# A change to a kernel

A Trainium2 kernel in raw Bass. Each change is traced through the code before it is run; then its result is given, and at the end why.

## The inputs

From the reference program:

~~~python
D_MODEL = 1024
BATCH = 1
SEQ = 1024
DEPTH = 1
DEC_BATCH = 8
DEC_SEQ = 1
PAST_LEN = 2048
PAGE_SIZE = 128
HEAD_DIM = 64
N_HEADS = D_MODEL // HEAD_DIM
NSA_HEADS = N_HEADS // 2
RET_HEADS = N_HEADS - NSA_HEADS
KV_GROUPS = 2
HPG = NSA_HEADS // KV_GROUPS
CMP_BLK = 32
CMP_STRIDE = 16
CMP_HID = 4 * HEAD_DIM
SEL_BLK = 64
SEL_TOPN = 16
WINDOW = 512
Q_BLK = 128
RET_CHUNK = 128
D_FF = ((8 * D_MODEL + 3 * 256 - 1) // (3 * 256)) * 256
NSA_W = NSA_HEADS * HEAD_DIM
KV_W = KV_GROUPS * HEAD_DIM
GATE_W = NSA_HEADS * 3
RET_W = RET_HEADS * HEAD_DIM
IN_COLS = NSA_W + 6 * KV_W + GATE_W + 4 * RET_W
SPLITS = [NSA_W, NSA_W + 6 * KV_W, NSA_W + 6 * KV_W + GATE_W,
          NSA_W + 6 * KV_W + GATE_W + RET_W, NSA_W + 6 * KV_W + GATE_W + 2 * RET_W,
          NSA_W + 6 * KV_W + GATE_W + 3 * RET_W]
ROPE_THETA = 10000.0
RMS_EPS = 1e-6
kernel_name = 'hybrid_nsa_retention_decode_step'
_drawn_inputs = setup_inputs
def setup_inputs(seed: int = 0) -> dict:
    key = jax.random.key(seed)
    ks = jax.random.split(key, 24)
    n_pages = PAST_LEN // PAGE_SIZE
    n_pool = (DEC_BATCH * n_pages * 5) // 4
    wbuf = min(WINDOW, PAST_LEN)
    f32 = jnp.float32
    def nrm(k, shape, s=1.0):
        return jax.random.normal(k, shape, f32) * s
    page_table = jax.random.permutation(ks[5], n_pool)[: DEC_BATCH * n_pages].reshape(DEC_BATCH, n_pages).astype(jnp.int32)
    return {
        'x_prompt': nrm(ks[0], (BATCH, SEQ, D_MODEL)),
        'x_sample': nrm(ks[1], (DEC_BATCH, DEC_SEQ, D_MODEL)),
        'cache_kv': nrm(ks[2], (DEPTH, n_pool, PAGE_SIZE, 4, KV_GROUPS, HEAD_DIM)),
        'cache_win': nrm(ks[3], (DEPTH, DEC_BATCH, wbuf, 2, KV_GROUPS, HEAD_DIM)),
        'state_ret': nrm(ks[4], (DEPTH, DEC_BATCH, RET_HEADS, HEAD_DIM, HEAD_DIM)),
        'page_table': page_table,
        'ln1': 1.0 + nrm(ks[6], (DEPTH, D_MODEL), 0.02),
        'w_in': nrm(ks[7], (DEPTH, D_MODEL, IN_COLS), D_MODEL ** -0.5),
        'cmp_pos_k': nrm(ks[8], (DEPTH, CMP_BLK, HEAD_DIM), 0.1),
        'cmp_w1_k': nrm(ks[9], (DEPTH, CMP_BLK * HEAD_DIM, CMP_HID), (CMP_BLK * HEAD_DIM) ** -0.5),
        'cmp_w2_k': nrm(ks[10], (DEPTH, CMP_HID, HEAD_DIM), CMP_HID ** -0.5),
        'cmp_pos_v': nrm(ks[11], (DEPTH, CMP_BLK, HEAD_DIM), 0.1),
        'cmp_w1_v': nrm(ks[12], (DEPTH, CMP_BLK * HEAD_DIM, CMP_HID), (CMP_BLK * HEAD_DIM) ** -0.5),
        'cmp_w2_v': nrm(ks[13], (DEPTH, CMP_HID, HEAD_DIM), CMP_HID ** -0.5),
        'w_out': nrm(ks[14], (DEPTH, D_MODEL, D_MODEL), D_MODEL ** -0.5),
        'ln2': 1.0 + nrm(ks[15], (DEPTH, D_MODEL), 0.02),
        'w_gate': nrm(ks[16], (DEPTH, D_MODEL, D_FF), D_MODEL ** -0.5),
        'w_up': nrm(ks[17], (DEPTH, D_MODEL, D_FF), D_MODEL ** -0.5),
        'w_down': nrm(ks[18], (DEPTH, D_FF, D_MODEL), D_FF ** -0.5),
        'ln_f': 1.0 + nrm(ks[19], (D_MODEL,), 0.02),
    }
def setup_inputs(seed=0):
    import zlib
    import numpy as np
    out = dict(_drawn_inputs(seed))
    spreads = {}
    factors = {'cmp_pos_k': 24.172, 'cmp_pos_v': 2.735, 'ln2': 4.082, 'ln_f': 8.03}
    for name, (base, spread) in spreads.items():
        noise = np.random.default_rng([zlib.crc32(name.encode()), seed]).standard_normal(out[name].shape)
        drawn = base * np.exp(spread * noise) if base else spread * noise
        out[name] = __import__('jax').numpy.asarray(drawn.astype(out[name].dtype))
    for name, factor in factors.items():
        out[name] = (out[name] * factor).astype(out[name].dtype)
    return out
~~~

## The kernel

This version passes the check below. Parts that the changes do not touch are left out, as marked.

~~~python
from contextlib import ExitStack
import concourse.bass as bass
import numpy as np
from concourse import mybir
F32 = mybir.dt.float32
F32R = mybir.dt.float32r
BF16 = mybir.dt.bfloat16
I32 = mybir.dt.int32
ALU = mybir.AluOpType
ACT = mybir.ActivationFunctionType
AX = mybir.AxisListType
P = 128
DM = 1024
KT = DM // P
SEQ = 1024
NB_SEQ = 8
# ... lines 17 to 19 left out
HD = 64
NT = 9
TP = SEQ // P
# ... lines 23 to 28 left out
CH = 16
HCH = CH // 2
NEG = -1e30
# ... lines 32 to 34 left out
QW, KVW, GW, RW = 512, 768, 24, 512
KV0 = QW
R0 = QW + KVW + GW
CHUNKS = [("ret", i) for i in range(4)] + ["kv", "win", "q"]
NCH = len(CHUNKS)
WIDTH = [512] * 5 + [256 + GW, 512]
NI = NCH * NT
NRAW = 5
NSLOT = 6
# ... lines 44 to 50 stand in the diff
    lg = np.log((1.0 - 2.0 ** (-5.0 - np.arange(8, dtype=np.float32))).astype(np.float32)).astype(np.float64)
    parts = []
    def put(name, a):
        a = np.asarray(a, np.float64).reshape(P, -1).astype(np.float32)
        CONST[name] = (sum(x.shape[1] for x in parts), a.shape[1])
        parts.append(a)
# ... lines 57 to 66 left out
    put("kdec", np.stack([np.exp((P - 1 - p) * lg[h]) * 0.125 for h in range(8)], 1))
    put("gchunk", np.stack([np.exp(P * lg[2 * hp + (p >= HD)]) for hp in range(4)], 1))
# ... lines 69 to 76 stand in the diff
    return np.ascontiguousarray(np.concatenate(parts, 1))
# ... lines 78 to 82 left out
class Semaphores:
    def __init__(self, nc, ctx):
# ... lines 85 to 95 stand in the diff
    def after(self, instruction):
# ... lines 97 to 99 left out
class Room:
    def __init__(self, arena, start):
        self.arena, self.at = arena, start
    def __call__(self, n):
        v = self.arena[:, self.at:self.at + n]
        self.at += n
        assert self.at <= self.arena.shape[1], self.at
        return v
def rows(t):
    return P if t < TP else NB_SEQ
def place_core(nc, ctx):
    core = ctx.enter_context(nc.sbuf_tensor("core", [P, CORE], F32))
    m = Named()
    m.banks = ctx.enter_context(nc.psum_tensor("banks", [P, 8, 512], F32))
    room = Room(core, 0)
    m.ident = room(P)
    m.lnb = room(DM)
# ... lines 117 to 123 left out
        at, n = CONST[name]
# ... lines 125 to 127 left out
    m.causal, m.edge, m.group = const_of("causal"), const_of("edge"), const_of("group")
# ... lines 129 to 134 left out
        m.cmp_mask = const_of("cmp").rearrange("p (t n) -> p t n", t=TP)
        m.tie = const_of("tie").rearrange("p (j i) -> p j i", j=NRANK)
def place_hidden(nc, ctx, m):
    halves = ctx.enter_context(nc.sbuf_tensor("hidden", [P, 16 * TOK + 16 * 512], F32R))
    room = Room(halves, 0)
# ... lines 140 to 155 left out
    m.state = [a(64) for _ in range(4)]
# ... lines 157 to 183 stand in the diff
    m.cmpg = b(4096).rearrange("p (v g t d) -> p v g t d", v=2, g=2, t=CH)
    sel = b(4096)
    m.selk, m.selv = (sel[:, 2048 * i:2048 * i + 2048].rearrange("p (h t n) -> p h t n", h=2, t=HCH) for i in range(2))
    w1k = b(4096)
    m.w1 = [w.rearrange("p (k n) -> p k n", k=16) for w in (w1k, w1v)]
    m.XT = b(2048).rearrange("p (j g c) -> p j g c", j=8, g=2)
# ... lines 190 to 195 stand in the diff
    x = Room(m.pool, 0)
    m.cmpb = x(4096).rearrange("p (h t n) -> p h t n", h=2, t=HCH)
    m.wink, m.winv = (x(512).rearrange("p (t n) -> p t n", t=4) for _ in range(2))
    m.kwb = x(512)
    m.rrow = x(512)
    m.G = [b(508).rearrange("p (m n) -> p m n", m=2) for i in range(2)]
    m.brow = b(256)
    m.osm = b(128)
    m.cg = m.mixT[:, 1, 0:900].rearrange("p (j i) -> p j i", j=NRANK)
    m.ce = m.mixT[:, 2, 0:900].rearrange("p (j i) -> p j i", j=NRANK)
    x = Room(m.lnb, 0)
    m.kcb, m.vcb = [x(128), x(128)], [x(128), x(128)]
# ... lines 208 to 223 stand in the diff
    m.h2T = [room(8 * TOK).rearrange("p (k t) -> p k t", k=8) for _ in range(2)]
# ... lines 225 to 244 left out
    kind = CHUNKS[n // NT]
    return kind in ("kv", "q") or (kind == "win" and n % NT < TP) or is_ret(n)
def turns_before(n):
    return sum(turns(k) for k in range(n))
# ... lines 249 to 251 left out
    kind, t = CHUNKS[n // NT], n % NT
# ... lines 253 to 258 left out
    return sum(8 if isinstance(kind, tuple) else 2 for kind in CHUNKS[:ch + 1])
# ... lines 260 to 272 left out
def round_to_hi(act, hi, x):
    return act.activation(hi, x, ACT.Copy)
# ... lines 275 to 280 stand in the diff
    steps = range(n0, n1 + 3)
# ... lines 282 to 289 left out
    with nc.Block() as block:
        @block.sync
        def _(sp):
            def load_chunk(ch):
# ... lines 294 to 296 left out
                for k0, k1, dst in ((0, KT - 1, main), (KT - 1, KT, rest)):
                    dst = dst.rearrange("p (k n) -> p k n", k=k1 - k0)
                    if isinstance(kind, tuple):
                        for j in range(4):
                            at = R0 + RW * j + P * kind[1]
                            sp.dma_start(dst[:, :, P * j:P * j + P], io.w_in[:, k0:k1, at:at + P]).then_inc(s["aw_in"], 16)
# ... lines 303 to 315 stand in the diff
                for i in range(2, NT):
                    sp.wait_ge(s["turned"], 2 * i - 2)
# ... lines 318 to 320 left out
            else:
                sp.dma_start(m.cst, io.const[:, P:P + m.cst.shape[1]]).then_inc(s["const_in"], 16)
            for n in range(n0, n1):
                kind, ch, t = CHUNKS[n // NT], n // NT, n % NT
                if t == 1 and ch + 1 < NCH and ch:
# ... lines 326 to 331 stand in the diff
                    sp.wait_ge(s["aw_lo"], KT * NCH)
# ... lines 333 to 336 left out
                sp.wait_ge(s["roped"], n + 1)
# ... lines 338 to 344 left out
                else:
                    src = slot[0:NB_SEQ, :].rearrange("b (j h e) -> b h j e", j=4, h=2)
                    for h2 in range(2):
                        sp.dma_start(io.ret_rows[:, 2 * kind[1] + h2, :, :], src[:, h2, :, :]).then_inc(out, 16)
            if first == 0:
                for hp in range(4):
                    sp.wait_ge(s["state_done"], TP * (hp + 1))
# ... lines 352 to 360 stand in the diff
            def norm(i):
# ... lines 362 to 366 left out
                act.activation(m.small[0:r, 16 + i:17 + i], m.small[0:r, i:i + 1], ACT.Sqrt,
                               bias=m.small[0:r, 64:65], scale=1.0 / DM).then_inc(s["rms_done"], 1)
# ... lines 369 to 431 left out
                    pool.tensor_tensor(y, x, cos, ALU.mult).then_inc(s["cos_done"], 1)
                    if kind in ("kv", "win") and t < TP:
                        dst, at = (m.vsel, 384) if kind == "kv" else (m.vwin, 128)
                        pool.tensor_copy(dst[:, t, :], slot[:, at:at + 128]).then_inc(s["vkept"], 1)
# ... lines 436 to 445 left out
        def _(dve):
# ... lines 447 to 454 left out
            def hidden_lo(i):
                for half in range(2):
                    dve.wait_ge(s["hT_hi"], 2 * i + half + 1)
                    b, (hi, lo) = turned_half(i, half)
                    rest_to_lo(dve, lo, b, hi).then_inc(s["hT_lo"], 1)
            def weights_lo(ch, k):
                dve.wait_ge(s["aw_hi"], KT * ch + k + 1)
                n = WIDTH[ch]
# ... lines 463 to 469 stand in the diff
                own.after(dve.memset(m.qbd, 0.0))
# ... lines 471 to 474 left out
            dve.wait_ge(s["const_in"], 16 if first == 0 else 32)
            for n in steps:
                if n < n1:
                    kind, ch, t = CHUNKS[n // NT], n // NT, n % NT
# ... lines 479 to 502 left out
                        dve.tensor_tensor(out, c, y, ALU.add).then_inc(s["roped"], 1)
                    else:
                        dve.tensor_tensor(x, c, y, ALU.add).then_inc(s["roped"], 1)
# ... lines 506 to 630 left out
def chunks_of(q):
    return (SEQ if q == 0 else PAST) // CH
# ... lines 633 to 643 left out
TURNS = turn_uses()
# ... lines 645 to 667 stand in the diff
    CMP, SEL, WINC = slice(0, 127), slice(127, 2176), slice(2176, 2688)
    SR = m.SR[0:8, :]
    bst = m.bst[0:8, :]
    NR = NB_SEQ * 8
# ... lines 672 to 674 left out
    ro, rk8, prod, qs = (m.rsm[0:NR, HD * j:HD * j + HD] for j in range(4))
# ... lines 676 to 680 left out
    with nc.Block() as block:
        @block.sync
        def _(sp):
            sp.dma_start(m.pages[0:1, :], io.table).then_inc(s["pages_in"], 16)
            for x, done in enumerate(("b_w_first", "b_w_in0")):
                dst, src = (w.rearrange("p (a k) n -> p a k n", a=4)[:, :, 2 * x:2 * x + 2, :] for w in (m.w1[0], io.w1[0]))
                for a in range(4):
                    sp.dma_start(dst[:, a, :, :], src[:, a, :, :]).then_inc(s[done], 16)
            for kv in range(2):
# ... lines 690 to 699 stand in the diff
                    half, at = divmod(pg, NPG // 2)
# ... lines 701 to 704 left out
            def retention_out():
                sp.wait_ge(s["r_o"], 1)
                sp.dma_start(io.ret_out.rearrange("b (h e) -> (b h) e", e=HD), ro).then_inc(s["r_o_out"], 16)
# ... lines 708 to 719 left out
            for step in STEPS_B:
# ... lines 721 to 727 left out
                if 1 <= q <= NB_SEQ:
# ... lines 729 to 731 left out
                    sp.dma_start(m.vcb[q % 2][127:128, :], io.kvs[q - 1:q, 384:512]).then_inc(s["last_values_in"], 16)
                q = step
                if 1 <= q <= NB_SEQ:
                    if q >= 2:
                        sp.wait_ge(s["b_turned"], TURN_AT["s", q - 1, 4] + 1)
                    pages(q, m.selk, 256, 128, "keys_in")
# ... lines 738 to 743 stand in the diff
                page = [pool.value_load(m.pages[0:1, x:x + 1], min_val=0, max_val=NPOOL - 1)
# ... lines 745 to 748 left out
                for pg in range(NPG):
                    half, at = divmod(pg, NPG // 2)
# ... lines 751 to 753 left out
            pool.wait_ge(s["cmp_early"], 16)
# ... lines 755 to 760 stand in the diff
                for kv in range(2 if q <= NB_SEQ else 0):
                    if q:
                        pool.wait_ge(s["cmp_in"], 16 * NPG * q)
                        pool.wait_ge(s["b_turned"], TURN_AT["kv"[kv], q - 1, 3] + 1)
# ... lines 765 to 775 stand in the diff
# ... lines 776 to 798 left out
            def compress(q, kv):
# ... lines 800 to 820 left out
                for i in range(4):
# ... lines 822 to 828 stand in the diff
                            last = pe.matmul(m.banks[:, 2 + mt, 0:2 * nb], m.w1[kv][:, k, P * mt:P * mt + P],
# ... lines 830 to 838 left out
            def compressed(q):
                nb = chunks_of(q) - 1
                pe.wait_ge(s["b_gelu"], 4 * q + 4)
                wait(pe, "pv_kept", q - 2)
# ... lines 843 to 850 stand in the diff
                        last = pe.matmul(m.banks[0:nb, 5, 64 * g:64 * g + 64], m.G[1][:, mt, nb * g:nb * g + nb],
# ... lines 852 to 921 left out
        def _(act):
# ... lines 923 to 960 left out
            for step in STEPS_B:
# ... lines 962 to 991 left out
                if q in SEQS_B:
                    nb = chunks_of(q) - 1
# ... lines 994 to 999 left out
                    if q == 0:
# ... lines 1001 to 1011 stand in the diff
        @block.vector
# ... lines 1013 to 1018 stand in the diff
                dve.tensor_reduce(sums, m.rsq.rearrange("p (t d) -> p t d", d=HD), AX.X, ALU.add
                                  ).then_inc(s["r_sums"], 1)
                dve.wait_ge(s["r_sums"], hp + 1)
            for hp in range(4):
# ... lines 1023 to 1025 left out
                own.after(dve.tensor_tensor(heads_o, heads_o, sums.unsqueeze(2).broadcast_to(heads_o.shape), ALU.mult))
# ... lines 1027 to 1033 stand in the diff
            own.after(dve.tensor_scalar(ro, rv, qk, None, ALU.mult))
# ... lines 1035 to 1047 left out
            dve.scalar_tensor_tensor(out=S0, in0=S0, scalar=m.gone[0:NR, :], in1=S2, op0=ALU.mult,
# ... lines 1049 to 1055 stand in the diff
                if gate is not None:
                    own.after(dve.tensor_tensor(out, total, gate, ALU.mult))
            def keep_keys(q, parts):
                wait(dve, "sc_done", 6 * (q - 1))
                for i in parts:
                    u = TURN_AT["s", q, i]
                    dve.wait_ge(s["b_turned"], u + 1)
# ... lines 1063 to 1125 left out
UNITS = [(t, hh, g, br) for t in range(TP) for hh in range(4) for g in range(2) for br in range(3)]
PER_TILE = 24
# ... lines 1128 to 1130 left out
def key_tiles(u):
    t, _, _, br = UNITS[u]
    return 1 if br == 0 else t + 1 if br == 1 else min(t, 4) + 1
# ... lines 1134 to 1151 left out
        for first in range(0, key_tiles(u), 4):
# ... lines 1153 to 1167 left out
TURNS_C, EVENTS_C = attention_events()
# ... lines 1169 to 1174 left out
def load_w_out(sp, s, m, io, k):
    slot, name = m.slot[k % NSLOT], f"wo_in{k % NSLOT}"
    if k < 4:
        for g in range(2):
            at = 256 * g + HD * k
            sp.dma_start(slot[HD * g:HD * g + HD, :], io.w_out[at:at + HD, :]).then_inc(s[name], 16)
    else:
        sp.dma_start(slot, io.w_out[P * k:P * k + P, :]).then_inc(s[name], 16)
def stage_attention(nc, s, m, io):
    wait = s.wait
    def scores_of(u, n):
# ... lines 1186 to 1192 stand in the diff
        if br == 0:
            return [(0, n, "cmp")]
        edge = [(0, P, "edge")] if br == 2 and t >= 4 else []
        lo = P * len(edge)
        return edge + [(x, min(512 * (x // 512 + 1), n - P), None) for x in ([lo] if lo < n - P else []) +
                       [y for y in (512,) if lo < y < n - P]] + [(n - P, n, "causal")]
    def ends_block(i):
        u, first, n = TURNS_C[i]
        return u % OBLK == OBLK - 1 and first + n == key_tiles(u)
# ... lines 1202 to 1223 stand in the diff
                    last.then_inc(s["c_scores"], 1)
                elif what == "T":
# ... lines 1226 to 1231 left out
                    else:
                        u, first, n = TURNS_C[i]
# ... lines 1234 to 1239 left out
                elif what == "V":
                    u, first, n = TURNS_C[i]
                    t, hh, g, br = UNITS[u]
# ... lines 1243 to 1245 left out
                    for x in range(n):
                        k = first + x + (t + 1 - key_tiles(u) if br == 2 else 0)
                        v = m.vcbP if br == 0 else m.vsel[:, k, :] if br == 1 else m.vwin[:, k, :]
                        last = pe.matmul(m.banks[:, 7, HD * (u % 8):HD * (u % 8) + HD],
                                         m.pts[i % 3][0:w, P * x:P * x + P], v[0:w, 64 * g:64 * g + 64],
                                         start=(first + x == 0), stop=(first + x == key_tiles(u) - 1))
# ... lines 1252 to 1263 stand in the diff
                    wait(act, "c_inverted", UNITS[i][0] - 1)
# ... lines 1265 to 1281 left out
                elif what == "V" and ends_block(i):
# ... lines 1283 to 1285 left out
                    act.activation(m.oraw[b // per % 2][:, OBLK * (b % per):OBLK * (b % per) + OBLK, :],
                                   m.banks[:, 7, :].rearrange("p (u d) -> p u d", u=OBLK),
# ... lines 1288 to 1299 stand in the diff
                                   ).then_inc(s["c_weighted"], 1)
# ... lines 1301 to 1306 stand in the diff
                    n = width(i)
                    out = scores_of(i, n)
                    dve.wait_ge(s["c_scores"], i + 1)
# ... lines 1310 to 1347 left out
def load_ffn_weights(sp, s, m, io, phase, g, r, first=0):
    part, what = divmod(phase, 2)
# ... lines 1350 to 1357 left out
def stage_mix_out(nc, s, m, io):
    wait = s.wait
    with nc.Block() as block:
# ... lines 1361 to 1449 left out
        def _(dve):
            own = Links(dve, s, "own_dve")
# ... lines 1452 to 1458 stand in the diff
                    x = m.xr[i % 2][0:r, :]
# ... lines 1460 to 1477 left out
def stage_feed_forward(nc, s, m, io):
    wait = s.wait
# ... lines 1480 to 1491 left out
            assert not tiles
# ... lines 1493 to 1499 stand in the diff
            load_x(1)
            for phase, n, at, _, _ in ph_pairs:
                first = 1 if phase == 0 else 0
# ... lines 1503 to 1619 left out
        def _(dve):
# ... lines 1621 to 1623 left out
            for phase, n, at, is_e, e_before in ph_pairs:
                with dve.Fori(0, n) as p:
                    if is_e:
                        for q in range(3):
# ... lines 1628 to 1632 left out
                            hi = m.aT[0][:, bass.ds(p, 1), tok[q]].rearrange("p f t -> p (f t)")
                            dve.tensor_copy(hi, m.sg[q]).then_inc(s["a_hi"], 1)
                    else:
                        for r in range(2):
                            for q in range(3):
# ... lines 1638 to 1641 left out
                                    add = dve.tensor_copy(y, b)
# ... lines 1643 to 1649 stand in the diff
                y = m.yT[:, n, lo:hi]
                dve.wait_ge(s["l_mm"], i + 1)
                dve.tensor_tensor(y, m.banks[:, i % 4, 0:hi - lo], y, ALU.add).then_inc(s["y_done"], 1)
# ... lines 1653 to 1669 left out
def build(nc, x_prompt, x_sample, cache_kv, cache_win, state_ret, page_table, ln1, w_in, cmp_pos_k, cmp_w1_k,
          cmp_w2_k, cmp_pos_v, cmp_w1_v, cmp_w2_v, w_out, ln2, w_gate, w_up, w_down, ln_f, const,
          y_prompt, y_sample, kv_prompt, kv_sample, win_prompt, win_sample, ret_prompt, ret_sample):
    io = Named()
    io.xp, io.xs = x_prompt[0], x_sample.rearrange("b s d -> (b s) d")
    io.const, io.ln1, io.ln2, io.ln_f = const, ln1, ln2, ln_f
    io.w_in = w_in[0].rearrange("(k p) n -> p k n", p=P)
    io.pool = cache_kv[0].rearrange("n (c t) s g d -> n c t (s g d)", t=HCH)
    io.kvp = kv_prompt[0, 0].rearrange("t s g d -> t (s g d)")
    io.kvs = kv_sample[0].rearrange("b t s g d -> (b t) (s g d)")
    io.winp = win_prompt[0, 0].rearrange("t s g d -> t (s g d)")
    io.cwin = cache_win[0].rearrange("b t s g d -> b t (s g d)")
    io.wins = win_sample[0].rearrange("b t s g d -> b t (s g d)")
    io.retp = ret_prompt[0, 0].rearrange("(a h) d e -> a (h d) e", h=2)
    io.state_in = state_ret[0].rearrange("b h d e -> (b h) (d e)")
    io.state_out = ret_sample[0].rearrange("b h d e -> (b h) (d e)")
    io.table = page_table.rearrange("b n -> (b n)").rearrange("(a n) -> a n", a=1)
    io.w1 = [w[0].rearrange("(k p) n -> p k n", p=P) for w in (cmp_w1_k, cmp_w1_v)]
    io.w2 = [w[0].rearrange("(m p) n -> p m n", p=P) for w in (cmp_w2_k, cmp_w2_v)]
    io.pos = [w[0].rearrange("(k t) d -> (t d) k", t=2) for w in (cmp_pos_k, cmp_pos_v)]
    io.w_out = w_out[0]
    io.w_gate, io.w_up = (w[0].rearrange("(k p) n -> p k n", p=P) for w in (w_gate, w_up))
    io.w_down = w_down[0].rearrange("(f p) n -> p f n", p=P)
    io.yp, io.ys = y_prompt[0], y_sample.rearrange("b s d -> (b s) d")
# ... lines 1694 to 1699 stand in the diff
        m = place_core(nc, ctx)
        with ExitStack() as kept:
            with ExitStack() as hidden:
# ... lines 1703 to 1706 left out
                place_kept(nc, kept, m)
# ... lines 1708 to 1716 stand in the diff
_INS = ['x_prompt', 'x_sample', 'cache_kv', 'cache_win', 'state_ret', 'page_table', 'ln1', 'w_in', 'cmp_pos_k',
# ... lines 1718 to 1732 left out
~~~

## The check

Each version is built for the chip and then run in the instruction-level simulator with its race detector on. The run must end, and the outputs must be finite and agree with the reference within bounds. A version can fail by a data race, a semaphore race, a deadlock, NaN or inf, wrong values, a read of memory that it has not written, or a refusal by the build. The simulator fills memory that was never written with NaN and refuses most reads of bytes that still belong to an earlier tile. The race detector takes semaphore waits and drains, with what follows from them, as order. Queue order serves between TensorE's matmuls and transposes, except in the row-tile case below; on another engine it does not order a compute instruction's write after an earlier compute instruction's read, whatever the distance. It also counts as data races, when nothing orders them, two engines on one PSUM bank and 32-partition quadrant, reads included; two matmuls from different row tiles of one tiling mode into one bank and quadrant; and two Pool instructions in which different Q7 cores both read or both write the same 16 partitions, the cores being counted from each operand's start partition. A wait on an engine's compute instruction covers its earlier compute instructions. Most reads of SBUF or PSUM bytes last written under another tensor's name are refused, padding included.

## Change 1, to the kernel above

~~~diff
--- before.py
+++ after.py
@@ -44,7 +44,10 @@
 FP = 8
 PARTS = [(0, 8), (8, 7), (15, 7)]
 CORE = P + DM + 256 + 8 * TOK + NSLOT * DM
-KEPT = 8 * SEQ + 64 + NT * GW + 8 + 24 + 192
+MASKS = 3 * P // 2 + TP * 32
+KEPT = 2 * SEQ + 64 + NT * GW + 8 + 24 + 128 + MASKS
+CMPK = 4 * 64
+PAIRS_C = 8 * SEQ + 2 * SEQ
 WORDS = CORE + 2 * 8 * TOK + 2 * FP * TOK + 4 * DM
 CONST = {}
 def constants():
@@ -69,8 +72,9 @@
     put("gone", np.exp(lg[p % 8]))
     put("causal", np.where(i[None, :] <= p[:, None], 0, NEG))
     put("edge", np.where(i[None, :] > p[:, None], 0, NEG))
-    n = np.arange(63)
-    put("cmp", np.stack([np.where(n[None, :] * CH + 31 <= t * P + p[:, None], 0, NEG) for t in range(TP)], 1))
+    n = np.arange(64)
+    put("cmp", np.stack([np.where((n[None, :] < 63) & (n[None, :] * CH + 31 <= t * P + p[:, None]), 0, NEG)
+                         for t in range(TP)], 1))
     r = np.arange(NRANK)
     put("tie", np.broadcast_to((r[None, :] < r[:, None]).astype(float), (P, NRANK, NRANK)))
     put("group", np.where((p[:, None] // 4 == np.arange(8)[None, :] // 4), 1.0, 0.0))
@@ -85,11 +89,14 @@
         self.nc, self.ctx, self.by_name, self.own_counts = nc, ctx, {}, {}
     def __getitem__(self, name):
         if name not in self.by_name:
-            self.by_name[name] = self.ctx.enter_context(self.nc.semaphore(name))
+            self.by_name[name] = self.nc.alloc_semaphore(name=name)
         return self.by_name[name]
     def wait(self, engine, name, value):
         if value > 0:
             engine.wait_ge(self[name], value)
+    def retire(self, names):
+        self.nc.clear_and_free_semaphores([self.by_name.pop(name) for name in names])
+        self.nc.all_engine_barrier()
 class Links:
     def __init__(self, engine, s, name):
         self.engine, self.sem, self.counts, self.name = engine, s[name], s.own_counts, name
@@ -157,27 +164,30 @@
 def place_kept(nc, ctx, m):
     room = Room(ctx.enter_context(nc.sbuf_tensor("kept", [P, KEPT], F32,
                                                  side="right")), 0)
-    m.qT = room(4 * SEQ).rearrange("p (h t) -> p h t", h=4)
     m.qbd = room(64).rearrange("p (b r) -> p b r", b=8)
-    m.kselT, m.kwinT = room(SEQ), room(SEQ)
     m.vsel = room(SEQ).rearrange("p (t n) -> p t n", t=TP)
     m.vwin = room(SEQ).rearrange("p (t n) -> p t n", t=TP)
     m.gates = room(NT * GW).rearrange("p (t n) -> p t n", t=NT)
     m.ksnew = room(8)
     m.gs = room(24).rearrange("p (b n) -> p b n", b=8)
-    m.kcbP, m.vcbP = room(64), room(128)
+    m.vcbP = room(128)
+    m.identb, m.causalb, m.edgeb = (room(P // 2).bitcast(BF16) for _ in range(3))
+    m.cmpb16 = room(TP * 32).bitcast(BF16).rearrange("p (t n) -> p t n", t=TP)
+    m.kcbP = ctx.enter_context(nc.sbuf_tensor("kept_pairs", [P, CMPK], F32R, side="right"))[:, :].rearrange(
+        "p (g v n) -> p g v n", g=2, v=2)
 def place_keys(nc, ctx, m):
     n = CONST["rope"][1]
     a = Room(ctx.enter_context(nc.sbuf_tensor("keys", [P, n + 4 * 512], F32, side="right")), 0)
     place_constants(m, a(n), P)
     m.t1, m.t2 = [a(512) for _ in range(2)], [a(512) for _ in range(2)]
     m.qp = [m.lnb[:, 512 * i:512 * i + 512] for i in range(2)]
+    room = Room(ctx.enter_context(nc.sbuf_tensor("turned_rows", [P, 6 * SEQ], F32, side="right")), 0)
+    m.qT = room(4 * SEQ).rearrange("p (h t) -> p h t", h=4)
+    m.kselT, m.kwinT = room(SEQ), room(SEQ)
 def place_mixer(nc, ctx, m):
-    arena = ctx.enter_context(nc.sbuf_tensor("arena", [P, WORDS - CORE - KEPT], F32))
+    arena = ctx.enter_context(nc.sbuf_tensor("arena", [P, WORDS - CORE - KEPT - CMPK], F32))
     room = Room(arena, 0)
     place_constants(m, room(NCONST - N_LATE), N_LATE)
-    m.identb, m.causalb, m.edgeb = (room(P // 2).bitcast(BF16) for _ in range(3))
-    m.cmpb16 = room(TP * 32).bitcast(BF16).rearrange("p (t n) -> p t n", t=TP)[:, :, 0:63]
     after_const = room.at
     b = Room(arena, after_const)
     w1v = b(4096)
@@ -190,6 +200,7 @@
     scores = b(2048 + 2688)
     m.kselb, m.SR = scores[:, 0:2048], scores[:, 2048:]
     m.w2 = [b(128).rearrange("p (m n) -> p m n", m=2) for _ in range(2)]
+    m.w2twice = b(256).rearrange("p (m n) -> p m n", m=2)
     m.posT = [b(16) for _ in range(2)]
     m.cbias = b(4)
     m.pages = b(NB_SEQ * PAST // PAGE).bitcast(I32)
@@ -208,16 +219,22 @@
     m.PT = x(168)
     m.bst, m.imp, m.blkm, m.pcn = x(40), x(32), x(32), x(128)
     m.rst = x(72)
+    m.kstage = [[m.pool[:, 2048 * a + 1024 * g:2048 * a + 1024 * g + 1024] for g in range(2)] for a in range(2)]
     m.S0, m.S2, m.rsq = scores[:, 0:4096], sel, sel[:, 0:1024]
     m.rsm = m.pool[:, 4096 + 512:4096 + 1024]
     m.R4 = m.kwb[:, 0:256].rearrange("p (j e) -> p j e", j=4)
-    c = Room(arena, after_const)
+def place_attention(nc, ctx, m):
+    room = Room(ctx.enter_context(nc.sbuf_tensor("pairs", [P, PAIRS_C], F32R)), 0)
+    m.keys = [[[room(SEQ) for _ in range(2)] for _ in range(2)] for _ in range(2)]
+    m.qs = [room(SEQ).rearrange("p (g h t) -> p g h t", g=2, h=4) for _ in range(2)]
+    c = Room(ctx.enter_context(nc.sbuf_tensor("softmax", [P, WORDS - CORE - KEPT - CMPK - PAIRS_C], F32)), 0)
     m.prob = [c(1024) for _ in range(4)]
-    m.qz = [c(8 * P).rearrange("p (h g t) -> p h g t", h=4, g=2) for _ in range(2)]
+    m.qstage = [c(SEQ).rearrange("p (g h t) -> p g h t", g=2, h=4) for _ in range(2)]
     m.pts = [c(512) for _ in range(3)]
     m.oraw = [c(24 * HD).rearrange("p (u d) -> p u d", u=24) for _ in range(2)]
     m.osum = c(512)
     m.sums, m.rsc, m.nmax = [c(24), c(24)], c(24), c(8)
+    m.kstage = [[m.pool[:, 2048 * a + 1024 * g:2048 * a + 1024 * g + 1024] for g in range(2)] for a in range(2)]
 def place_feed_forward(nc, ctx, m):
     halves = ctx.enter_context(nc.sbuf_tensor("halves", [P, WORDS - CORE], F32R))
     room = Room(halves, 0)
@@ -275,6 +292,10 @@
 def rest_to_lo(engine, lo, x, hi):
     return engine.tensor_tensor(lo, x, hi.bitcast(F32), ALU.subtract)
 TURN_STEPS = (3, 6)
+PROJECT_ONLY = ("x_in0", "x_in1", "ident_in", "aw_in", "aw_hi", "aw_lo", "turned", "hT_hi", "hT_lo", "h_done", "rms_done",
+                "raw_done", "roped", "tkept", "tturned", "cos_done", "proj_done", "vkept", "w_used", "att_done",
+                "att_masked", "kd_done", "o_done", "state_done", "state_out", "gates_kept", "gates_late", "gate_done",
+                "turned_out", "rows_out") + tuple(f"slot_out{k}" for k in range(5))
 def stage_project(nc, s, m, io, first, end):
     wait = s.wait
     n0, n1 = first * NT, end * NT
@@ -303,13 +324,16 @@
                     else:
                         at = {"kv": KV0, "win": KV0 + 512, "q": 0}[kind]
                         sp.dma_start(dst[:, :, 0:WIDTH[ch]], io.w_in[:, k0:k1, at:at + WIDTH[ch]]).then_inc(s["aw_in"], 16)
+            def store_queries(t):
+                sp.dma_start(io.turned_queries[:, :, t * P:(t + 1) * P].rearrange("h p t -> p h t"),
+                             m.qT[:, :, t * P:(t + 1) * P]).then_inc(s["turned_out"], 16)
             def load_x(i):
                 src = io.xp[i * P:(i + 1) * P, :] if i < TP else io.xs
                 sp.dma_start(m.xt[i % 2][0:rows(i), :], src).then_inc(s[f"x_in{i % 2}"], 16)
             if first == 0:
                 load_x(0)
                 sp.dma_start(m.ident, io.const[:, 0:P]).then_inc(s["ident_in"], 16)
-                sp.dma_start(m.lnb, io.ln1[0:1, :].to_broadcast((P, DM))).then_inc(s["ln1_in"], 16)
+                sp.dma_start(m.lnb, io.ln1[0:1, :].to_broadcast((P, DM))).then_inc(s["ln_in"], 16)
                 load_x(1)
                 load_chunk(0)
                 sp.dma_start(m.cst, io.const[:, P:P + N_EARLY]).then_inc(s["const_in"], 16)
@@ -326,6 +350,12 @@
                     load_chunk(ch + 1)
                 if n == NT + 5:
                     sp.dma_start(io.wins[:, 0:WIN - 1, :], io.cwin[:, 1:WIN, :]).then_inc(s["rows_out"], 16)
+                if ch in (5, 6) and t == 2:
+                    sp.wait_ge(s["tkept"], turns_before(n))
+                    sp.dma_start(io.turned_keys[ch - 5], (m.kselT, m.kwinT)[ch - 5]).then_inc(s["turned_out"], 16)
+                if kind == "q" and t >= 2:
+                    sp.wait_ge(s["tkept"], turns_before(n - 1))
+                    store_queries(t - 2)
                 if n == NI - 5:
                     for k in range(NRAW):
                         wait(sp, f"slot_out{k}", 16 * stored_before(NI + (k - NI) % NRAW))
@@ -352,9 +382,12 @@
                     sp.dma_start(io.retp[hp], m.state[hp]).then_inc(s["state_out"], 16)
                 sp.wait_ge(s["state_out"], 64)
             else:
+                sp.wait_ge(s["tkept"], turns_before(NI - 1))
+                store_queries(TP - 1)
                 sp.wait_ge(s["gate_done"], NT)
                 sp.dma_start(io.gate_rows, m.gates[0:NB_SEQ, TP, :]).then_inc(s["rows_out"], 16)
                 sp.wait_ge(s["rows_out"], 32)
+                sp.wait_ge(s["turned_out"], 16 * (2 + TP))
         @block.scalar
         def _(act):
             own = Links(act, s, "own_act")
@@ -463,7 +496,7 @@
                 rest_to_lo(dve, m.wk[k][1][:, 0:n], staged(ch, k), m.wk[k][0][:, 0:n]).then_inc(s["aw_lo"], 1)
             if first == 0:
                 dve.memset(m.small[:, 64:65], EPS).then_inc(s["a_dve_const"], 1)
-                dve.wait_ge(s["ln1_in"], 16)
+                dve.wait_ge(s["ln_in"], 16)
                 norm(0)
                 hidden_lo(0)
             else:
@@ -645,23 +678,8 @@
 TURN_AT = {u: i for i, u in enumerate(TURNS)}
 def kept_by(count, dve):
     return sum((u[0] == "s") == dve for u in TURNS[:count])
-def pad_queries(pool, s, m, t):
-    if t >= 2:
-        pool.wait_ge(s["c_scores"], 24 * (t - 1))
-    for g in range(2):
-        at = slice(HD * g, HD * g + HD)
-        pool.tensor_copy(m.qz[t % 2][at, :, g, :], m.qT[at, :, P * t:P * t + P]).then_inc(s["c_queries"], 1)
-def prepare_attention(pool, s, m):
-    for b16, f32 in ((m.identb, m.ident), (m.cmpb16, m.cmp_mask), (m.causalb, m.causal), (m.edgeb, m.edge)):
-        pool.tensor_copy(b16, f32).then_inc(s["c_masks"], 1)
-    pool.wait_ge(s["b_turned"], TURN_AT["v", NB_SEQ, 3] + 1)
-    for t in range(2):
-        if t:
-            pool.wait_ge(s["c_queries"], 2 * t)
-        pool.memset(m.qz[t], 0.0).then_inc(s["c_zeroed"], 1)
-        pool.wait_ge(s["c_zeroed"], t + 1)
-        pad_queries(pool, s, m, t)
-    pool.wait_ge(s["c_queries"], 4)
+def stored_masks(m):
+    return (m.identb, m.ident), (m.cmpb16, m.cmp_mask), (m.causalb, m.causal), (m.edgeb, m.edge)
 def stage_sequences(nc, s, m, io):
     wait = s.wait
     NPG = PAST // PAGE
@@ -690,10 +708,13 @@
                 if kv:
                     sp.dma_start(m.w1[kv], io.w1[kv]).then_inc(s[f"b_w_in{kv}"], 16)
                 sp.dma_start(m.w2[kv], io.w2[kv]).then_inc(s[f"b_w_in{kv}"], 16)
+                if kv == 0:
+                    for half in range(2):
+                        sp.dma_start(m.w2twice[:, :, HD * half:HD * half + HD], io.w2[0]).then_inc(s["b_w_in0"], 16)
                 with nc.allow_non_contiguous_dma(reason="the 32 x 64 position rows, turned"):
                     sp.dma_start(m.posT[kv], io.pos[kv]).then_inc(s[f"b_w_in{kv}"], 16)
             sp.dma_start(m.R4[0:NR, :, :], io.ret_rows.rearrange("b h j e -> (b h) j e")).then_inc(s["r_rows_in"], 16)
-            sp.dma_start(m.gs[0:8, :, :], io.gate_rows.rearrange("b (r n) -> r b n", r=8)).then_inc(s["gs_in"], 16)
+            sp.dma_start(m.gs[0:8, :, :], io.gate_rows.rearrange("b (r n) -> r b n", r=8)).then_inc(s["r_rows_in"], 16)
             sp.wait_ge(s["pages_in"], 16)
             def pages(q, dst, lo, n, done):
                 for pg, page in enumerate(page_of[q]):
@@ -738,6 +759,12 @@
                     sp.dma_start(m.wink, io.wins[q - 1, :, :].rearrange("(p t) n -> p t n", t=4)[:, :, 0:128]
                                  ).then_inc(s["keys_in"], 16)
                 load_blocks(step + 2)
+            sp.wait_ge(s["b_grouped"], 2 * (NB_SEQ + 1))
+            for what in range(2):
+                for g in range(2):
+                    for half in range(2):
+                        sp.dma_start(m.kstage[what][g][HD * half:HD * half + HD, :],
+                                     io.turned_keys[what, HD * g:HD * g + HD, :]).then_inc(s["c_keys_in"], 16)
         @block.gpsimd
         def _(pool):
             def load_values(q):
@@ -755,6 +782,11 @@
             for q in range(NB_SEQ + 3):
                 if q == 1:
                     pool.wait_ge(s["pages_in"], 16)
+                if q == 2:
+                    pool.wait_ge(s["b_kc_kept"], 1)
+                    nb = chunks_of(0) - 1
+                    rest_to_lo(pool, m.kcbP[:, :, 1, 0:nb], m.kcb[0].rearrange("p (g n) -> p g n", g=2)[:, :, 0:nb],
+                               m.kcbP[:, :, 0, 0:nb]).then_inc(s["b_kcp_lo"], 1)
                 if q >= 3:
                     load_values(q - 2)
                 n = CH if q else HCH
@@ -765,11 +797,14 @@
                     pool.tensor_copy(m.cmpg[:, kv, :, 0:n, :],
                                      m.cmpb.rearrange("p h t n -> p (h t) n")[:, 0:n, P * kv:P * kv + P]
                                      .rearrange("p t (g d) -> p g t d", g=2)).then_inc(s["b_grouped"], 1)
-            prepare_attention(pool, s, m)
+            pool.wait_ge(s["const_in"], 48)
+            for b16, f32 in stored_masks(m):
+                pool.tensor_copy(b16, f32).then_inc(s["c_masks"], 1)
+            pool.wait_ge(s["c_masks"], 4)
         @block.tensor
         def _(pe):
             def position_bias(kv):
-                pe.wait_ge(s[f"b_w_in{kv}"], 48 if kv else 96)
+                pe.wait_ge(s[f"b_w_in{kv}"], 48 if kv else 128)
                 for k in range(16):
                     last = pe.matmul(m.banks[0:1, 4, 0:256], m.posT[kv][:, k:k + 1], m.w1[kv][:, k, :],
                                      start=(k == 0), stop=(k == 15))
@@ -822,7 +857,7 @@
                     if i in (1, 2):
                         turn_rows(i + 1)
                     if done == 0 and i % 2 == 0:
-                        pe.wait_ge(s["b_w_in0" if i else "b_w_first"], 96 if i else 64)
+                        pe.wait_ge(s["b_w_in0" if i else "b_w_first"], 128 if i else 64)
                     pe.wait_ge(s["b_kept_act"], kept_by(TURN_AT["kv"[kv], q, i] + 1, False))
                     for k in (i, 4 + i, 8 + i, 12 + i):
                         for mt in range(2):
@@ -843,8 +878,11 @@
                 wait(pe, "pt_kept", q - 2)
                 for g in range(2):
                     for mt in range(2):
-                        last = pe.matmul(m.banks[64 * g:64 * g + 64, 4, 0:nb], m.w2[0][:, mt, :],
-                                         m.G[0][:, mt, nb * g:nb * g + nb], start=(mt == 0), stop=(mt == 1))
+                        out, w = m.banks[64 * g:64 * g + 64, 4, 0:nb], m.w2[0]
+                        if q == 0:
+                            out, w = m.banks[:, 4, 64 * g:64 * g + nb], m.w2twice
+                        last = pe.matmul(out, w[:, mt, :], m.G[0][:, mt, nb * g:nb * g + nb],
+                                         start=(mt == 0), stop=(mt == 1))
                 last.then_inc(s["b_kc"], 1)
                 for g in range(2):
                     for mt in range(2):
@@ -1001,11 +1039,19 @@
                         act.wait_ge(s["r_ssum"], 1)
                         act.activation(rms, ss, ACT.Sqrt, bias=m.small[0:NR, 64:65], scale=1.0 / HD
                                        ).then_inc(s["r_srms"], 1)
-                    kc, vc = (m.kcbP, m.vcbP) if q == 0 else (m.kcb[q % 2], m.vcb[q % 2])
+                    kc, vc = m.kcb[q % 2], m.vcb[q % 2] if q else m.vcbP
                     act.wait_ge(s["b_kc"], q + 1)
+                    if q == 2:
+                        act.wait_ge(s["b_kcp_lo"], 1)
                     if q:
                         act.activation(kc[:, 127:128], m.ksnew[:, q - 1:q], ACT.Copy)
-                    act.activation(kc[:, 0:nb], m.banks[:, 4, 0:nb], ACT.Copy).then_inc(s["b_kc_kept"], 1)
+                        act.activation(kc[:, 0:nb], m.banks[:, 4, 0:nb], ACT.Copy).then_inc(s["b_kc_kept"], 1)
+                    else:
+                        act.wait_ge(s["b_cleared"], 2)
+                        turned = m.banks[:, 4, 0:128].rearrange("p (g n) -> p g n", g=2)[:, :, 0:nb]
+                        round_to_hi(act, m.kcbP[:, :, 0, 0:nb], turned)
+                        act.activation(m.kcb[0].rearrange("p (g n) -> p g n", g=2)[:, :, 0:nb], turned, ACT.Copy
+                                       ).then_inc(s["b_kc_kept"], 1)
                     act.wait_ge(s["b_vc"], q + 1)
                     wait(act, "pv_done", q - 2)
                     act.activation(vc[0:nb, :], m.banks[0:nb, 5, 0:128], ACT.Copy).then_inc(s["b_vc_kept"], 1)
@@ -1013,6 +1059,8 @@
         def _(dve):
             own = Links(dve, s, "own_dve")
             own.after(dve.memset(m.blkm[0:8, :], 0.0))
+            dve.memset(m.kcbP.bitcast(F32), 0.0).then_inc(s["b_cleared"], 1)
+            dve.memset(m.vcbP, 0.0).then_inc(s["b_cleared"], 1)
             for hp in range(4):
                 o, sums = m.oall[hp], m.rst[:, 16 * hp:16 * hp + 16]
                 own.after(dve.tensor_tensor(m.rsq.rearrange("p (t n) -> p t n", t=TP), o, o, ALU.mult))
@@ -1027,7 +1075,7 @@
                 dve.tensor_tensor(m.oall[hp], m.oall[hp], m.gall[hp], ALU.mult).then_inc(s["r_gated"], 1)
             dve.wait_ge(s["r_gated"], 4)
             dve.wait_ge(s["const_in"], 48)
-            dve.wait_ge(s["r_rows_in"], 16)
+            dve.wait_ge(s["r_rows_in"], 32)
             own.after(dve.tensor_scalar(rk8, rk, 0.125, None, ALU.mult))
             own.after(dve.tensor_tensor(prod, rq, rk8, ALU.mult))
             own.after(dve.tensor_reduce(qk, prod, AX.X, ALU.add))
@@ -1049,7 +1097,7 @@
                                      op1=ALU.add).then_inc(s["r_new_state"], 1)
             dve.wait_ge(s["r_new_state"], 1)
             dve.wait_ge(s["r_state_out"], 16)
-            dve.wait_ge(s["gs_in"], 16)
+            dve.wait_ge(s["r_rows_in"], 32)
             def inverse(total, gate, out):
                 own.after(dve.tensor_scalar(total, total, 1e-30, None, ALU.max))
                 own.after(dve.reciprocal(total, total))
@@ -1186,7 +1234,7 @@
         b = BANK_C[UNITS[u][3]]
         return m.banks[:, b:min(b + 2, 5), :].rearrange("p a n -> p (a n)")[:, 0:n]
     def width(u):
-        return 63 if UNITS[u][3] == 0 else P * key_tiles(u)
+        return 64 if UNITS[u][3] == 0 else P * key_tiles(u)
     def pieces(u):
         t, _, _, br = UNITS[u]
         n = width(u)
@@ -1202,22 +1250,38 @@
     with nc.Block() as block:
         @block.sync
         def _(sp):
+            def load_queries(t):
+                for g in range(2):
+                    src = io.turned_queries[:, HD * g:HD * g + HD, P * t:P * t + P].rearrange("h d t -> d h t")
+                    for half in range(2):
+                        sp.dma_start(m.qstage[t % 2][HD * half:HD * half + HD, g, :, :], src
+                                     ).then_inc(s[f"c_q_in{t % 2}"], 16)
+            for t in range(2):
+                load_queries(t)
+            sp.wait_ge(s["c_keys_lo"], 4)
             for k in range(NSLOT):
                 load_w_out(sp, s, m, io, k)
-            sp.dma_start(m.lnb, io.ln2[0:1, :].to_broadcast((P, DM))).then_inc(s["ln2_in"], 16)
+            for t in range(2, TP):
+                sp.wait_ge(s["c_queries"], t - 1)
+                load_queries(t)
+            sp.dma_start(m.lnb, io.ln2[0:1, :].to_broadcast((P, DM))).then_inc(s["ln_in"], 16)
         @block.tensor
         def _(pe):
             pe.wait_ge(s["c_masks"], 4)
             for what, i in EVENTS_C:
                 if what == "S":
                     t, hh, g, br = UNITS[i]
-                    pe.wait_ge(s["c_queries"], 2 * t + 2)
+                    pe.wait_ge(s["c_queries"], t + 1)
+                    if t == 0 and hh == 0 and br:
+                        pe.wait_ge(s["c_keys_lo"], 2 * g + br)
                     wait(pe, "c_exp", i - 2)
-                    first = P * (t + 1) - width(i)
-                    keys = m.kcbP if br == 0 else m.kselT if br == 1 else m.kwinT[:, first:first + width(i)]
+                    first = P * (t + 1) - width(i) if br == 2 else 0
+                    pair = [m.kcbP[:, g, v, :] if br == 0 else m.keys[br - 1][g][v] for v in range(2)]
                     out = scores_of(i, width(i))
                     for lo, hi, mask in pieces(i):
-                        last = pe.matmul(out[:, lo:hi], m.qz[t % 2][:, hh, g, :], keys[:, lo:hi], start=True, stop=not mask)
+                        for v in range(2):
+                            last = pe.matmul(out[:, lo:hi], m.qs[t % 2][:, g, hh, :], pair[v][:, first + lo:first + hi],
+                                             start=(v == 0), stop=(v == 1 and not mask))
                         if mask:
                             add = {"cmp": m.cmpb16[:, t, :], "causal": m.causalb, "edge": m.edgeb}[mask]
                             last = pe.matmul(out[:, lo:hi], m.identb, add, start=False, stop=True)
@@ -1252,12 +1316,25 @@
                     last.then_inc(s["c_pv"], 1)
         @block.scalar
         def _(act):
+            def queries_hi(t):
+                act.wait_ge(s[f"c_q_in{t % 2}"], 64 * (t // 2 + 1))
+                wait(act, "c_scores", PER_TILE * (t - 1))
+                round_to_hi(act, m.qs[t % 2], m.qstage[t % 2]).then_inc(s["c_q_hi"], 1)
+            queries_hi(0)
+            act.wait_ge(s["c_keys_in"], 128)
+            for g in range(2):
+                for what in range(2):
+                    round_to_hi(act, m.keys[what][g][0], m.kstage[what][g]).then_inc(s["c_keys_hi"], 1)
+            queries_hi(1)
             order = list(EVENTS_C)
             for x, (what, i) in enumerate(EVENTS_C):
                 if what == "V" and ends_block(i) and order[x - 1][0] == "S":
                     order[x - 1], order[x] = order[x], order[x - 1]
             for what, i in order:
                 if what == "S":
+                    t = i // PER_TILE + 1
+                    if i % PER_TILE == 4 and 2 <= t < TP:
+                        queries_hi(t)
                     act.wait_ge(s["c_max"], i + 1)
                     if i >= 4:
                         act.wait_ge(s["c_turned"], 1 + max(k for k, x in enumerate(TURNS_C) if x[0] == i - 4))
@@ -1288,12 +1365,15 @@
                                    ACT.Copy).then_inc(s["c_okept"], 1)
         @block.gpsimd
         def _(pool):
-            for t in range(TP):
-                if t + 2 < TP:
-                    pad_queries(pool, s, m, t + 2)
-                if t == TP - 1:
-                    break
-                pool.wait_ge(s["c_queries"], 2 * min(t + 3, TP))
+            def queries_lo(t):
+                pool.wait_ge(s["c_q_hi"], t + 1)
+                low = slice(HD, P)
+                rest_to_lo(pool, m.qs[t % 2][low], m.qstage[t % 2][low], m.qs[t % 2][low]).then_inc(s["c_queries"], 1)
+            queries_lo(0)
+            queries_lo(1)
+            for t in range(TP - 1):
+                if t and t + 1 < TP:
+                    queries_lo(t + 1)
                 pool.wait_ge(s["c_inverted"], t + 1)
                 pool.wait_ge(s["c_okept"], PER_TILE // OBLK * (t + 1))
                 pool.tensor_tensor(m.oraw[t % 2], m.oraw[t % 2], m.rsc.unsqueeze(2).broadcast_to((P, PER_TILE, HD)), ALU.mult
@@ -1301,6 +1381,10 @@
         @block.vector
         def _(dve):
             own = Links(dve, s, "own_dve")
+            for g in range(2):
+                for what in range(2):
+                    dve.wait_ge(s["c_keys_hi"], 2 * g + what + 1)
+                    rest_to_lo(dve, m.keys[what][g][1], m.kstage[what][g], m.keys[what][g][0]).then_inc(s["c_keys_lo"], 1)
             for what, i in EVENTS_C:
                 if what == "S":
                     t, hh, g, br = UNITS[i]
@@ -1452,7 +1536,7 @@
             for k in range(8):
                 dve.wait_ge(s["wo_hi"], k + 1)
                 rest_to_lo(dve, m.wo[1][:, k, :], m.slot[k % NSLOT], m.wo[0][:, k, :]).then_inc(s["wo_lo"], 1)
-            dve.wait_ge(s["ln2_in"], 16)
+            dve.wait_ge(s["ln_in"], 32)
             for i in range(NT + 1):
                 if i < NT:
                     r = rows(i)
@@ -1493,7 +1577,7 @@
     with nc.Block() as block:
         @block.sync
         def _(sp):
-            sp.dma_start(m.lnb, io.ln_f.rearrange("(a n) -> a n", a=1).to_broadcast((P, DM))).then_inc(s["lnf_in"], 16)
+            sp.dma_start(m.lnb, io.ln_f.rearrange("(a n) -> a n", a=1).to_broadcast((P, DM))).then_inc(s["ln_in"], 16)
             def load_x(i):
                 sp.dma_start(m.gx[i % 4][0:rows(i), :], io.mid[i * P:i * P + rows(i), :]).then_inc(s[f"g_x{i % 4}"], 16)
             load_x(0)
@@ -1643,7 +1727,7 @@
                                 else:
                                     add = dve.tensor_tensor(y, b, y, ALU.add)
                                 add.then_inc(s["y_drained" if r == 0 else "odd_drained"], 1)
-            dve.wait_ge(s["lnf_in"], 16)
+            dve.wait_ge(s["ln_in"], 48)
             def products(j, n):
                 i = KT * j + n
                 lo, hi = group_tok[j]
@@ -1694,6 +1778,8 @@
     io.mid = nc.dram_tensor("mid", (TOK, DM), F32).ap()
     io.gate_rows = nc.dram_tensor("gate_rows", (NB_SEQ, GW), F32).ap()
     io.ret_rows = nc.dram_tensor("ret_rows", (NB_SEQ, 8, 4, HD), F32).ap()
+    io.turned_keys = nc.dram_tensor("turned_keys", (2, P, SEQ), F32).ap()
+    io.turned_queries = nc.dram_tensor("turned_queries", (4, P, SEQ), F32).ap()
     io.ret_out = nc.dram_tensor("ret_out", (NB_SEQ, 512), F32).ap()
     with ExitStack() as ctx:
         s = Semaphores(nc, ctx)
@@ -1708,9 +1794,13 @@
                 with ExitStack() as part:
                     place_keys(nc, part, m)
                     stage_project(nc, s, m, io, 4, NCH)
-            place_mixer(nc, kept, m)
-            stage_sequences(nc, s, m, io)
-            stage_attention(nc, s, m, io)
+            s.retire(PROJECT_ONLY)
+            with ExitStack() as part:
+                place_mixer(nc, part, m)
+                stage_sequences(nc, s, m, io)
+            with ExitStack() as part:
+                place_attention(nc, part, m)
+                stage_attention(nc, s, m, io)
         place_feed_forward(nc, ctx, m)
         stage_mix_out(nc, s, m, io)
         stage_feed_forward(nc, s, m, io)
~~~

### Trace

1. Hunks in order.
- `KEPT` shrinks; `MASKS`, `CMPK` = 256 and `PAIRS_C` = 10240 are new.
- The `cmp` mask grows to 64 columns, with column 63 NEG.
- Semaphores come from `alloc_semaphore`; `retire` clears and frees them, then runs a barrier.
- `place_kept`: the masks move in; `kcbP` becomes F32R `[P,2,2,64]`.
- `place_keys`: `qT`, `kselT`, `kwinT` move to `turned_rows`.
- `place_mixer`: `w2twice` and `kstage` (in `m.pool`) are added.
- `place_attention`: `keys`, `qs` (F32R) and `qstage`.
- `stage_project`: stores to `turned_keys` and `turned_queries` on `turned_out`; `ln_in` is merged.
- `stage_sequences`: `w2twice` loads, `gs` on `r_rows_in`, `kstage` loads, Pool `rest_to_lo` into `kcbP`, mask copies, the bank 4 layout for q = 0, and memsets on `b_cleared`.
- `stage_attention`: `qstage` loads, hi/lo halves, two matmuls per piece.
- `ln_in` waits 32 and 48; `build` is rescoped.

2. Merged counts.
- `ln_in` reaches 16, 32 and 48 in three separate blocks, and each wait equals the total issued so far. It is not in `PROJECT_ONLY`.
- `r_rows_in` has two DMAs, and both waits are now 32.
- `b_w_in0` was 96 and gains two DMAs: 128, which both PE waits use.
- `turned_out` has two key stores and eight query stores (t-2 = 0..6 in the loop, 7 after): 160 = `16 * (2 + TP)`.

3. Does `tkept` cover the stores? `turns` is true for kv and q, and for ret and win with t < 8.
- At ch = 5, t = 2, n = 47: `turns_before(47)` = 43, which includes every kv turn (n = 36..44).
- At ch = 6, t = 2, n = 56: it includes win t = 0..7.
- For q at t: `turns_before(n-1)` counts through n-2, which is tile t-2.
- After the loop, `turns_before(62)` counts through n = 61, which is q tile 7.
- The increments of `tkept` are left out. If they lag by `TURN_STEPS` and need a slot store that SP issues later, the wait could block; those lines are not printed.

4. `retire`. The clear follows the end of the project block, where SP has waited for `rows_out` 32 and `turned_out` 160. Are slot stores finished? `slot_out0..4` are cleared. Their last stores go through `.then_inc(out, 16)`, and the printed wait at `n == NI - 5` uses `stored_before(NI + ...)`, a total over all trips. Whether the q chunk has slot stores stands in lines left out. Every name must exist for `pop`, and several are created in unprinted lines. What the clear orders, the Trainium skill does not say.

5. The `kstage` loads overwrite `m.pool[:, 0:4096]`, which is `cmpb`.
- Pool reads it with `tensor_copy(m.cmpg..., m.cmpb...)`, incrementing `b_grouped` twice for q = 0..8, 18 in all.
- SP waits for `2 * (NB_SEQ + 1)` = 18, so all Pool reads are finished.
- `wink` starts at 4096 and `rsm` at 4608, both outside the range.
- Eight DMAs give 128, which matches `act.wait_ge(s["c_keys_in"], 128)`.

6. The `load_w_out` slots are now behind `sp.wait_ge(s["c_keys_lo"], 4)`. DVE's fourth `rest_to_lo` follows `c_keys_hi` 4, so all ACT and DVE reads of `kstage` end before the slots are overwritten.

7. `kcbP`.
- DVE zeroes it and `vcbP` (`b_cleared` 1, 2), and ACT waits for 2 before `round_to_hi`.
- ACT writes hi columns 0..62, then `kcb[0]`, which carries `b_kc_kept`. That wait covers the earlier hi write.
- Pool waits for `b_kc_kept` 1, reads both and writes lo.
- ACT at q = 2 overwrites `kcb[0]` only after `b_kcp_lo` 1.
- Can Pool at q = 2 block ACT's q = 0 keep? Pool has by then grouped q = 0 and 1, and `compressed(0)` needs `b_gelu` 4, which depends only on sequence 0. The order of `STEPS_B` is left out.
- `dve.memset(m.kcbP.bitcast(F32), 0.0)` writes fp32 into a tensor that a matmul later reads as F32R at column 63. Whether the build demands a rounding writer, the Trainium skill does not say. `vcbP` row 63 is zero, and the mask sends column 63 to NEG.

8. Bank 4 for q = 0. The groups occupy columns 0..62 and 64..126 on all 128 partitions, and each is finished before the next `start`. The Trainium skill, "PSUM — Partial Sum Buffer", states that `first_mm` clears bits and not data, so g = 0 keeps its sums. `w2twice` is `[P,2,128]`, so M = 128 and both halves hold the same keys. ACT reads only `0:nb` of each group.

9. The mask copies on Pool.
- These are four consecutive copies, all starting at partition 0, so each core stays on its own partitions.
- Pool now waits for `const_in` 48 and then `c_masks` 4.
- The old wait on `b_turned` guarded `qz` only, and the masks now live in `kept`.

10. Query arithmetic. After ACT, `qs` holds hi on both halves; after Pool, partitions 64..127 hold lo. Keys are duplicated over both halves. The sum over v is (qh+ql)·kh + (qh+ql)·kl, the full product. `start=(v == 0)` opens each piece. The second piece in a bank starts after the first piece's stop. `c_keys_lo` order is (g0,sel) = 1, (g0,win) = 2, (g1,sel) = 3, (g1,win) = 4, which equals `2 * g + br`. The window offset `first` is applied in the slice.

11. The query ring.
- `c_q_in{t%2}` gains 64 per load, and ACT waits for `64 * (t // 2 + 1)`.
- SP reloads tile t after `c_queries` t-1, which is `queries_lo(t-2)`, itself behind ACT's read. Two loads are therefore never in flight on one semaphore.
- ACT's `queries_hi(2)` at i = 28 waits for `c_scores` 24, when PE has finished tile 0; t = 7 at i = 148 waits for 144.
- Pool calls `queries_lo(2)` at t = 1, after weighting tile 0, which needs `c_inverted` 1 and `c_okept` 3. Neither depends on tile 2.

12. Pool operand partitions. `low = slice(HD, P)` makes `rest_to_lo(pool, m.qs[t % 2][low], m.qstage[t % 2][low], m.qs[t % 2][low])` start at partition 64 for all operands.
- Counted from the start partition, core 0 takes partitions 64..79. The weighting instruction starts at 0, so there core 4 takes them.
- The check counts different cores both reading or both writing the same 16 partitions as a race. The Trainium skill, "GPSIMD Engine Reference", warns that consecutive Pool instructions are no barrier between cores.
- The removed code waited `pool.wait_ge(s["c_queries"], 2 * min(t + 3, TP))` between its partition-64 copy and the weighting, and also waited on `c_queries` around its memsets. The new loop has no such wait.

13. Do the other waits cover it?
- t = 0: the weighting waits for `c_inverted` 1. That follows tile 0's scores, which waited only for `c_queries` 1. `queries_lo(1)` is covered if DVE or ACT passed a score of i ≥ 24 first, which depends on the unprinted event skew.
- t = 1: `queries_lo(2)` then `c_inverted` 2 has the same dependence on i ≥ 48.
- In reverse, weighting tile 0 is followed by `queries_lo(2)`, whose only wait is `c_q_hi` 3. ACT issues that at i = 28, after `c_q_in0` 128 and `c_scores` 24. Neither follows `c_weighted` 1. SP's reload follows `c_keys_lo` 4 and `c_queries` 1 only. No printed line orders the pair, and both read and write partitions 64..127 under different cores.

14. Weighing. The counts, arithmetic and buffer reuse close on printed lines. `retire` and the F32R memset stay undecided. The dropped Pool self-wait leaves the partition-64 `rest_to_lo` unordered against the partition-0 weighting, on every schedule unless unprinted waits cover it. The forecast is a data race between those Pool instructions in `stage_attention`.

Verdict before the run: it fails with a data race (chance of passing: 30 in 100).

### Result

The version failed with a data race.

~~~text
RaceCondition: Serialization hazard (Pool instruction with Q7 core 4 reading SBUF partitions 64-79 then Pool instruction with Q7 core 0 reading SBUF partitions 64-79): the earlier instruction is Pool instruction #270 and engine Pool is only synchronized with Pool instructions through #269 when the current instruction issues; two Q7 cores both reading, or both writing, the same 16 SBUF partitions at the same time can corrupt data and hang the Pool engine (seen on trn2 hardware). Make the Pool engine wait for the earlier instruction's completion before it issues the current one.
Earlier instruction:
I-17567 :  PL TensorTensor wait:S[c_okept]>=3 out=[dt.float32@softmax_set+7680:[[23688, 128], [1, 1536]]] in=[dt.float32@softmax_set+7680:[[23688, 128], [1, 1536]], dt.float32@softmax_set+11312:[[23688, 128], [1, 24], [0, 64]]] op=AluOpType.mult  update:S[c_weighted]++1
Current instruction:
I-17569 :  PL TensorTensor wait:S[c_q_hi]>=3 out=[dt.float32r@pairs_set+663552:[[10240, 64], [1, 1024]]] in=[dt.float32@softmax_set+1520128:[[23688, 64], [1, 1024]], dt.float32@pairs_set+663552:[[10240, 64], [1, 1024]]] op=AluOpType.subtract  update:S[c_queries]++1
~~~

## Trying a fix

Step 13 names this pair: instruction #270, weighting tile 0, has core 4 on partitions 64-79; `queries_lo(2)`, waiting only for `c_q_hi` 3, puts core 0 there. Pool needs `c_weighted` before each such subtraction and, for the reverse order, `c_queries` before each weighting.

~~~diff
--- before.py
+++ after.py
@@ -1374,5 +1374,7 @@
             for t in range(TP - 1):
                 if t and t + 1 < TP:
+                    pool.wait_ge(s["c_weighted"], t)
                     queries_lo(t + 1)
+                pool.wait_ge(s["c_queries"], t + 2)
                 pool.wait_ge(s["c_inverted"], t + 1)
                 pool.wait_ge(s["c_okept"], PER_TILE // OBLK * (t + 1))
~~~

At trip t exactly t weightings and t + 2 query subtractions have been issued, so both waits cover all earlier Pool work with the other core mapping; the last needs are 6 and 8. Each awaited increment comes from an instruction already ahead in Pool's queue, so no cycle arises. The remaining risk is a fault the stop at tile 2 hid: a later trip of the query ring, the merged `ln_in`, or values with the 64th compressed column. The printed counts close, so passing is likelier. Chance of passing: 77 in 100.

The patched version passed the check.

The run confirms that the pair is gone and that no further fault shows in the check; the patched version was not run on a chip. `c_weighted` cures the fault. "`c_queries` before each weighting" overstates the need: the failing run passed trip 0's weighting without it, so there that order already came from other waits and the added wait repeats it; no run tested that wait alone. The overlap of a weighting with the next subtraction, which is given up, was the fault itself.

## Why change 1 failed

The check's rule decides: two Pool instructions in which different Q7 cores both read, or both write, the same 16 partitions need a wait or an explicit drain between them, even on different tensors. The passing kernel's copy after weighting tile 0 waited for `c_scores` 48, which likely followed `c_weighted` 1 through lines left out. The Trainium skill, "GPSIMD Engine Reference", confirms that consecutive Pool instructions are no barrier between cores; the message adds possible corruption or a hang on trn2.

The trace in hindsight. Step 13 decided it, by its reverse case.

Step 14 is false in its blame: "The dropped Pool self-wait leaves" this pair unordered. That wait on `c_queries` stood between copy and weighting; the reported order is weighting, then `rest_to_lo`, and needs `c_weighted`.

The opposite order, the first suspicion of step 13, is closed in the patched version by `c_queries` t + 2. The failing run passed it at trip 0 without a report, and no run shows whether a later trip would fail alone.

Steps 3, 4, 7 and 13 rested partly on left-out lines. Step 14's "close on printed lines" is therefore too strong for the counts: the body of `is_ret`, on which `turns_before(47)` = 43 rests, and the increments of `tkept` are not printed. The patched version keeps `retire`, the `tkept` waits and the F32R memset, which settles them for the build and the simulator.

To carry over. Count the Q7 cores from each operand's start partition. Where different cores of two Pool instructions both read, or both write, the same 16 partitions, look for a wait that follows the earlier instruction's completion, or an explicit drain, whichever of the two comes first and even when the tensors differ.
